# A change to a kernel

A Trainium2 kernel in raw Bass. Each change is traced through the code before it is run; then its result is given, and at the end why.

## The inputs

From the reference program:

~~~python
D_MODEL = 1024
BATCH = 1
SEQ = 512
DEPTH = 2
DEC_BATCH = 8
DEC_SEQ = 4
PAST_LEN = 4096
PAGE_SIZE = 128
D_MIX = 2 * D_MODEL
D_CONV = D_MIX // 2
D_SSD = D_MIX - D_CONV
SSD_HEAD_DIM = 64
SSD_HEADS = D_SSD // SSD_HEAD_DIM
SSD_GROUPS = 2
SSD_HEADS_PER_GROUP = SSD_HEADS // SSD_GROUPS
SSD_STATE = 128
SSD_CONV = 4
SSD_CHUNK = 128
SHORT_CONV = 3
D_XBC = D_SSD + 2 * SSD_GROUPS * SSD_STATE
D_IN_PROJ = 3 * D_CONV + D_SSD + D_XBC + SSD_HEADS
D_FF = 2816
N_EXPERTS = 8
TOP_K = 2
D_FF_EXPERT = D_FF // TOP_K
N_DENSE = (DEPTH + 1) // 2
N_MOE = DEPTH // 2
EPS = 1e-6
kernel_name = 'hymba_style_shortconv_ssd_hybrid_step'
~~~

The reference program's inputs, by name, type and shape:

~~~text
x_prompt: float32 [1, 512, 1024]
x_sample: float32 [8, 4, 1024]
c_prompt: float32 [1, 1024]
c_sample: float32 [8, 1024]
state_conva: float32 [2, 8, 2, 1024]
state_convb: float32 [2, 8, 3, 1536]
state_ssm: float32 [2, 8, 16, 64, 128]
ada_w: float32 [2, 1024, 6144]
ada_b: float32 [2, 6144]
norm_pre_mix: float32 [2, 1024]
norm_post_mix: float32 [2, 1024]
norm_pre_ffn: float32 [2, 1024]
norm_post_ffn: float32 [2, 1024]
w_in: float32 [2, 1024, 5648]
w_out: float32 [2, 2048, 1024]
conva_w: float32 [2, 3, 1024]
convb_w: float32 [2, 4, 1536]
convb_b: float32 [2, 1536]
dt_bias: float32 [2, 16]
a_log: float32 [2, 16]
d_skip: float32 [2, 16]
ssd_norm: float32 [2, 1024]
ffd_w_gate: float32 [1, 1024, 2816]
ffd_w_up: float32 [1, 1024, 2816]
ffd_w_down: float32 [1, 2816, 1024]
moe_router: float32 [1, 1024, 8]
moe_w_gate: float32 [1, 8, 1024, 1408]
moe_w_up: float32 [1, 8, 1024, 1408]
moe_w_down: float32 [1, 8, 1408, 1024]
~~~

## The kernel

This version passes the check below. Parts that the changes do not touch are left out, as marked.

~~~python
from contextlib import ExitStack
import numpy as np
import concourse.bass as bass
from concourse import mybir
ALU = mybir.AluOpType
ACT = mybir.ActivationFunctionType
F32 = mybir.dt.float32
F32R = mybir.dt.float32r
AX_X = mybir.AxisListType.X
P = 128
D = 1024
KT = D // P
SEQ = 512
NB, TS = 8, 4
NS = NB * TS
T = SEQ + NS
HALF = T // 2
DEPTH = 2
HEADS, HD, NST = 16, 64, 128
GROUPS = 2
GH = HEADS // GROUPS
GT = KT // GROUPS
CH = 128
NCH = SEQ // CH
XBC = 12
FT = 11
NE = 8
NEXP = (2, NE)
CAP = P
MAXU = (2 * T + NE * (CAP - 1)) // CAP
SLAB = KT * P
SLABMAX = FT * P
# ... lines 33 to 36 left out
SUP, ADA_FIRST, ADA_RING = 4, KT, 4
SUPT = 4 * SUP
EARLY, GAP = 0, 3
def columns(*fields):
    at, out = 0, {}
    for name, n in fields:
        out[name] = (at, at + n)
        at += n
    return out, at
PACK, NPACK = columns(("ada_b", MODS), ("pre_mix", KT), ("post_mix", KT), ("pre_ffn", KT), ("post_ffn", KT),
# ... lines 47 to 53 stand in the diff
RAWS, RING = 3, 4
RAW_COLS, RING_COLS = 4 * SLAB, 4 * 4 * P
HALF_CHUNK, D0, D1, REST = 5, 6, 7, 8
LOADS = (0, 1, 2, 3, 4, HALF_CHUNK, REST, D0, D1)
BUFFER = {0: 0, 1: 1, 2: 2, 3: 0, 4: 1, HALF_CHUNK: RAWS, REST: 2, D0: 0, D1: 1}
# ... lines 59 to 69 left out
GROUPS_OF = group_table()
# ... lines 71 to 80 left out
class Tally:
    def __init__(self, sem, engine):
        self.sem, self.engine, self.base, self.n = sem, engine, 0, 0
    def step(self, ins):
        ins.then_inc(self.sem, 1)
# ... lines 86 to 96 left out
def hybrid_decoder(nc, xT, cT, pack, const, count, w_router, s_conva, s_convb, s_ssm, w_ada, w_xbc, w_mix, w_out, w_gu0, w_dn0, w_gu1,
# ... lines 98 to 101 left out
    with ExitStack() as ctx:
        def sb(name, shape, dt=F32, where=ctx):
            return where.enter_context(nc.sbuf_tensor(name, shape, dt))
        def sem(name):
            return ctx.enter_context(nc.semaphore(name))
        with ExitStack() as over_pairs:
            wlr = sb("wlr", [P, RING, RING_COLS], F32R, over_pairs)
        raw = sb("raw", [P, 2, SLABMAX])
# ... lines 110 to 116 left out
        cond = sb("cond", [P, KT, 32])
# ... lines 118 to 125 left out
        h_hi = sb("h_hi", [P, KT, T], F32R)
        h_lo = sb("h_lo", [P, KT, T], F32R)
        xreg = sb("xreg", [P, KT * T])
# ... lines 129 to 131 left out
        with ExitStack() as other_mods:
            sb("beside_narrow", [P, 2 * KT * HEADS], F32, other_mods)
            adaw = sb("adaw", [P, ADA_RING, SUP * 512], F32, other_mods)
        with ExitStack() as mixer:
            ya_hi = sb("ya_hi", [P, KT, T], F32R, mixer)
            ya_lo = sb("ya_lo", [P, KT, T], F32R, mixer)
# ... lines 138 to 145 stand in the diff
            f = sb("f", [P, KT, T], F32, experts)
        with ExitStack() as routed:
            with ExitStack() as rows_out:
# ... lines 149 to 154 left out
            rawr = sb("rawr", [P, RAWS, RAW_COLS], F32, routed)
# ... lines 156 to 173 left out
        ps = ctx.enter_context(nc.psum_tensor("ps", [P, 8, 512], F32))
        def con(name):
            a, b = CONST[name]
            return cst[:, a:b]
# ... lines 178 to 187 left out
        def halves(v):
            return v.rearrange("p (a b) -> p a b", a=2)
# ... lines 190 to 193 left out
        ident, tri, ones = con("ident"), con("tri"), con("ones").to_broadcast([P, P])
# ... lines 195 to 204 left out
        S = view(xreg, 2048, GROUPS, GH * HD)
# ... lines 206 to 242 left out
        nar_t = gc_s
# ... lines 244 to 265 left out
        def raw_load(load, ns, width):
            to = raw_half if load == HALF_CHUNK else rawr[:, BUFFER[load], :]
            return to[:, 0:ns * width].rearrange("p (n c) -> p n c", n=ns)
        def raw_group(g):
            _, at, k0, kn, s0, ns = GROUPS_OF[g]
# ... lines 271 to 276 left out
        pr = view(tables, 1024, 5, NE)
        pm = view(tables, 1064, 5)
        rank = view(tables, 1072, 5, NE)
# ... lines 280 to 286 stand in the diff
        slabs_used = sem("slabs_used")
        taken = [sem("taken0"), sem("taken1")]
        ada_landed = [sem("ada_landed%d" % q) for q in range(ADA_FIRST)]
        ada_used = sem("ada_used")
        ada_out = sem("ada_out")
        cond_ready = sem("cond_ready")
        sq_ready, stat_done, rstd_ready = sem("sq_ready"), sem("stat_done"), sem("rstd_ready")
        smp_ready, t_ready, hhi_ready, h_ready = sem("smp_ready"), sem("t_ready"), sem("hhi_ready"), sem("h_ready")
        x_ready = sem("x_ready")
        act_steps, dve_steps = sem("act_steps"), sem("dve_steps")
        narhi_ready, nar_ready, nar_done, nar_taken = (sem("narhi_ready"), sem("nar_ready"), sem("nar_done"),
                                                       sem("nar_taken"))
        dt_done, dt_x, dt_e, dA_ready = sem("dt_done"), sem("dt_x"), sem("dt_e"), sem("dA_ready")
# ... lines 300 to 336 left out
        FIRST, USES = [], []
        pair = 0
        for L in range(DEPTH):
            FIRST.append({"xbc": pair, "mix": pair + N_XBC // 2, "outA": pair + (N_XBC + N_MIX) // 2,
                          "outB": pair + (N_XBC + N_MIX + KT) // 2, "exp": pair + (N_XBC + N_MIX) // 2 + KT})
            pair += LAYER_PAIRS
        def bank(s):
# ... lines 344 to 349 stand in the diff
        def ada_slot(M, k):
            if M == EARLY:
# ... lines 352 to 358 stand in the diff
        block = ctx.enter_context(nc.Block())
# ... lines 360 to 377 stand in the diff
                with sp.Fori(0, KT) as i:
                    load_pair(i + first["outA"], lambda s: w_out[L, i * 2 + s], SLAB)
                def expert(u, e):
                    with sp.Fori(0, FT) as j:
                        load_pair(u * EP + j + first["exp"], lambda s: w_gu0[e, j * 2 + s], SLAB)
# ... lines 383 to 387 left out
                else:
                    def load(u, e, i, first=False):
                        from_load, of_last = before_load(i)
                        split = last_group(from_load) + 1
                        if not first:
                            sp.wait_ge(grp_split, u * NGRP + (split if of_last else split + NGRP))
                            if i == D0:
                                sp.sem_inc(load_now, 1)
                        if i < HALF_CHUNK:
                            src = w_gu1[e, 4 * i:4 * i + 4]
                        elif i == HALF_CHUNK:
                            src = w_gu1[e, 4 * i:4 * i + 2]
                        elif i == REST:
                            src = w_dn1[e, 0:KT, :, SLAB:SLABMAX]
                        else:
                            src = w_dn1[e, 4 * (i - D0):4 * (i - D0) + 4, :, 0:SLAB]
                        sp.dma_start(raw_load(i, src.shape[0], src.shape[2]), src.rearrange("n p c -> p n c")
                                     ).then_inc(slot_in[BUFFER[i]], 16)
                    sp.wait_ge(x_ready, (2 * L + 1) * KT)
                    for i in LOADS[:RAWS]:
                        load(0, 0, i, True)
                    for c in range(NCH + 1):
                        rows = CH if c < NCH else NS
                        sp.wait_ge(rows_ready, c + 1)
                        sp.dma_start(h_rows[c * CH:c * CH + rows, :], htok[0:rows, c, :]).then_inc(h_out, 16)
                    for i in LOADS[RAWS:]:
                        load(0, 0, i)
                    sp.wait_ge(table_ready, 1)
                    n = sp.value_load(units[0:1, 0:1], min_val=2, max_val=MAXU)
                    with sp.Fori(1, n) as u:
                        e = sp.value_load(units[0:1, bass.ds(u + 1, 1)], min_val=0, max_val=NE - 1)
                        for i in LOADS:
                            load(u, e, i)
                            if i == 3:
                                sp.wait_ge(y_taken, u * 2 + 2)
                                sp.dma_start(y_rows[u], yu[:, :]).then_inc(y_stored, 16)
                    sp.wait_ge(y_end, 2)
                    sp.dma_start(y_rows[n], yu[:, :]).then_inc(y_last, 16)
            for k in range(0, KT, 2):
                sp.wait_ge(x_ready, (DEPTH * 2 - 1) * KT + k + 2)
                sp.dma_start(yT[:, k * T:(k + 2) * T], xreg[:, k * T:(k + 2) * T]).then_inc(y_out, 16)
            sp.wait_ge(y_out, 16 * (KT // 2))
        @block.gpsimd
        def _(pool):
            def ada_load(M, ks):
                for k in ks:
                    to, landed, _ = ada_slot(M, k)
                    if M != EARLY:
# ... lines 436 to 441 stand in the diff
                    pool.wait_ge(x_ready, 2 * KT * L)
                    pool.dma_start(x_spill, xreg[:, :]).then_inc(spill_out, 16)
                pool.dma_start(win_in_b, s_convb[L]).then_inc(win_landed, 16)
                pool.dma_start(win_in_a, s_conva[L]).then_inc(win_landed, 16)
                ada_load(3 * L + 1, range(ADA_RING))
# ... lines 447 to 449 left out
                nc.gpsimd.tensor_copy(usa[:, :, :, 0:2], win_in_a.rearrange("p (k b t) -> p k b t", k=KT, b=NB)
                                      ).then_inc(windows_in, 1)
                pool.wait_ge(h_ready, (2 * L + 1) * KT)
# ... lines 453 to 459 stand in the diff
                    pool.wait_ge(chunk_pe, i + (KT * L + 1))
                    for j in range(GT):
                        nc.gpsimd.tensor_copy(x_st[j], mix[:, (i % 2) * GT + j, bass.ds((i // 2) * CH, CH)])
                    nc.gpsimd.tensor_copy(B_st, mix[:, i % 2 + B0, bass.ds((i // 2) * CH, CH)])
                    nc.gpsimd.tensor_copy(dA_st, dA[:, i // 2, bass.ds((i % 2) * GH, GH)]).then_inc(staged, 1)
                    pool.wait_ge(chunk_act, i * 2 + (1 + 2 * KT * L))
                    nc.gpsimd.tensor_tensor(Ce, Ce, mix[:, i % 2 + C0, bass.ds((i // 2) * CH, CH)].unsqueeze(
                        1).broadcast_to([P, GH, CH]), ALU.mult).then_inc(chunk_Ce, 1)
# ... lines 468 to 475 left out
                pool.dma_start(o_sp[L], xreg[:, 2048:3072]).then_inc(state_out, 16)
# ... lines 477 to 484 left out
                pool.dma_start(o_bp[L], nbp.rearrange("p k t -> p (k t)")).then_inc(windows_out, 16)
                pool.wait_ge(stat_done, NORMS * L + GATE + 2)
# ... lines 487 to 495 stand in the diff
                    pool.wait_ge(zero_made, 1)
                    pool.dma_start(iota, count).then_inc(iota_in, 16)
                    for i in range(MAXU + 1):
                        pool.wait_ge(slabs_used, (FIRST[0]["exp"] + i) * 2 + PRIME)
# ... lines 500 to 509 left out
                def fetch_results(s, c):
                    rows = CH if c < NCH else NS
                    nc.gpsimd.indirect_dma_start(
                        y_got_tile(s, c)[0:rows], None, y_rows.rearrange("n p d -> (n p) d"),
                        bass.IndirectOffsetOnAxis(ap=y_row[0:rows, s, c:c + 1], axis=0)).then_inc(y_got[s][c], 16)
# ... lines 515 to 533 left out
        def _(act):
            st = Tally(act_steps, act)
            def hi(m, s, cols, where=None):
                src, landed, value = where or (raw[:, s, :], raw_landed[s], m * 16 + 16)
                act.wait_ge(landed, value)
                act.wait_ge(slabs_used, m * 2 + (s + 1))
                nc.scalar.copy(whi[:, s, 0:cols], src[:, 0:cols]).then_inc(hi_split, 1)
            def used(m, s):
                act.wait_ge(slabs_used, m * 2 + (s + 1 + PRIME))
# ... lines 543 to 545 left out
            def make_rstd(idx, n, to):
# ... lines 547 to 549 left out
                st.step(nc.scalar.activation(halves(to), sums(idx % NORMS), ACT.Ln, scale=1.0 / n, bias=con("eps")))
                st.settle()
                nc.scalar.activation(to, to, ACT.Exp, scale=-0.5).then_inc(rstd_ready, 1)
            def modulate(L, nth, shift):
                act.wait_ge(smp_ready, 2 * L + nth + 1)
# ... lines 555 to 561 stand in the diff
                    nc.scalar.copy(h_hi[:, k, 0:SEQ], sq[:, k, 0:SEQ]).then_inc(hhi_ready, 1)
                scaled = []
                for k in range(KT):
                    act.wait_ge(t_ready, base + k + 1)
                    st.step(nc.scalar.activation(sq[:, k, 0:SEQ], sq[:, k, 0:SEQ], ACT.Identity,
                                                 scale=coef[:, k, 0:1], bias=mod[:, L, k + shift, 0:1]))
                    scaled.append(st.base + st.n)
# ... lines 569 to 578 stand in the diff
                with act.Fori(0, KT) as k:
# ... lines 580 to 587 stand in the diff
                nc.scalar.activation(sp_e, sp_e, ACT.Exp).then_inc(dt_e, 1)
                act.wait_ge(dt_x, 2 * L + 2)
                nc.scalar.activation(sp_l, sp_t, ACT.Ln).then_inc(dt_e, 1)
                load_silu()
                with act.Fori(0, N_XBC // 2) as i:
                    for s in range(2):
# ... lines 594 to 596 left out
                        nc.scalar.copy(halves(ub[:, 3:3 + T]), bank(s)).then_inc(taken[s], 1)
# ... lines 598 to 609 left out
                with act.Fori(0, KT) as i:
                    mA, mB = i * 2 + first["mix"], i * 2 + (first["mix"] + 1)
                    used(mA, 0)
                    nc.scalar.copy(halves(gc_s), bank(0)).then_inc(taken[0], 1)
# ... lines 614 to 621 left out
                    nc.scalar.copy(ya_hi[:, i, :], ya_f).then_inc(yahi_ready, 1)
                    hi(mB + 1, 0, SLAB)
                    used(mB, 1)
                    nc.scalar.copy(halves(mix[:, i + XBC, :]), bank(1)).then_inc(taken[1], 1)
                    hi(mB + 1, 1, SLAB)
                act.wait_ge(taken[1], first["outA"] + 1)
# ... lines 628 to 633 left out
                def first_half(i, s):
# ... lines 635 to 638 left out
                    nc.scalar.copy(halves(x[:, i * 2 + s, :]), bank(s)).then_inc(taken[s], 1)
# ... lines 640 to 699 left out
                else:
# ... lines 701 to 784 left out
                    for i, c in enumerate(LAST_ORDER):
                        rows = CH if c < NCH else NS
                        if i % 2 == 0:
                            nc.scalar.activation(y_got_tile(1, c)[0:rows], y_got_tile(1, c)[0:rows], ACT.Copy,
                                                 scale=ssq[0:rows, c:c + 1]).then_inc(y_normed, 1)
                    continue
                for k in range(KT):
                    act.wait_ge(taken[k % 2], first["exp"] + EP * NEXP[0] - (N_DOWN // 2) + k // 2 + 2)
# ... lines 793 to 795 left out
        def _(dve):
            st = Tally(dve_steps, dve)
            v = nc.vector
            def lo(m, s, cols, where=None):
                dve.wait_ge(hi_split, m * 2 + (s + 1))
                src = where[0] if where else raw[:, s, :]
                v.tensor_tensor(wlo[:, s, 0:cols], src[:, 0:cols], whi[:, s, 0:cols].bitcast(F32), ALU.subtract
                                ).then_inc(lo_split, 1)
            def used(m, s):
                dve.wait_ge(slabs_used, m * 2 + (s + 1 + PRIME))
# ... lines 806 to 821 left out
            def modulate(L, nth, idx, gain, shift, scale):
                if nth or L:
                    dve.wait_ge(x_ready, (2 * L + nth) * KT)
# ... lines 825 to 829 left out
                base = (2 * L + nth)
                with dve.Fori(0, KT) as k:
                    v.tensor_tensor(sq[:, k, 0:SEQ], x[:, k, 0:SEQ], rstd[:, 0:SEQ], ALU.mult).then_inc(t_ready, 1)
                dve.wait_ge(hhi_ready, base * (KT + 1) + 1)
# ... lines 834 to 843 stand in the diff
                                    ).then_inc(h_ready, 1)
# ... lines 845 to 852 stand in the diff
                times_rstd_samples(src)
                link(v.tensor_tensor(x[:, :, SEQ:T], smp, old[:, :, SEQ:T], ALU.add))
                made = []
                for k in range(KT + 1):
# ... lines 857 to 859 left out
                    if k:
                        dve.wait_ge(dve_steps, made[k - 1])
                        v.scalar_tensor_tensor(x[:, k - 1, 0:SEQ], scaled[:, k - 1, 0:SEQ], coef[:, k - 1, 0:1],
                                               old[:, k - 1, 0:SEQ], ALU.mult, ALU.add).then_inc(x_ready, 1)
            def convolve(weights, taps, i, windows, tails, bias, before):
# ... lines 865 to 870 left out
                for j in range(taps):
# ... lines 872 to 876 left out
                    else:
                        st.settle()
                        st.step(v.scalar_tensor_tensor(acc[:, 0:SEQ], a_p, w, acc[:, 0:SEQ], ALU.mult, ALU.add))
                        last = v.scalar_tensor_tensor(seqs(acc[:, SEQ:T]), a_s, w, seqs(acc[:, SEQ:T]), ALU.mult,
# ... lines 881 to 884 left out
            dve.sem_inc(lo_split, PRIME)
            dve.sem_inc(taken[0], 1)
            dve.sem_inc(taken[1], 1)
# ... lines 888 to 896 stand in the diff
                if M:
                    dve.wait_ge(ada_out, M)
                st.step(v.transpose(modT[:, :, :], ps[:, mod_bank(M), :].rearrange("p (t b) -> p t b", t=SUPT)))
                st.settle()
                v.tensor_tensor(mod[:, L, t:t + SUPT, :], modT[:, :, 0:NM], over(prm(L, "ada_b")[:, t:t + SUPT], NM),
                                ALU.add).then_inc(ada_out, 1)
            ada_take(EARLY)
            for L in range(DEPTH):
                first = FIRST[L]
                dve.wait_ge(ada_out, 3 * L + 1)
                if L == 0:
# ... lines 908 to 913 stand in the diff
                dve.wait_ge(dt_done, L + 1)
                bias = prm(L, "dt_bias").unsqueeze(1).broadcast_to([P, NCH, HEADS])
                st.step(v.tensor_tensor(sp_x[:, 0:NCH, :], ps[:, 5, 0:64].rearrange("p (c h) -> p c h", c=NCH), bias,
# ... lines 917 to 931 left out
                v.tensor_tensor(dA_s[0:NS], dA[0:NS, NCH:NCH + 1, :].broadcast_to([NS, NB, HEADS]),
                                over(con("in_seq")[0:NS], HEADS), ALU.mult).then_inc(dA_ready, 1)
                dve.wait_ge(windows_in, 2 * (L + 1))
                for part in range(2):
                    with dve.Fori(0, N_XBC // 4) as i:
                        outer = st.enter(i, 2 * 9)
                        for s in range(2):
                            t = i * 2 + (s + part * (N_XBC // 2))
                            m = i + (first["xbc"] + part * (N_XBC // 4))
                            dve.wait_ge(taken[s], m + 2)
                            convolve(prm(L, "convb"), 4, t, usb, nbp, prm(L, "convb_b")[:, bass.ds(t, 1)],
# ... lines 943 to 949 stand in the diff
                dve.wait_ge(cum_done, L + 1)
                st.step(v.tensor_copy(cum[:, 0:NCH, :], ps[:, 7, 0:64].rearrange("p (c h) -> p c h", c=NCH)))
                link(v.tensor_copy(cum[0:NS, NCH, :], ps[0:NS, 7, 128:144]))
# ... lines 953 to 978 left out
                with dve.Fori(0, KT) as i:
# ... lines 980 to 998 left out
                    v.tensor_tensor(E, E, cbm.unsqueeze(1).broadcast_to([P, GH, CH]), ALU.mult).then_inc(chunk_G, 1)
# ... lines 1000 to 1022 left out
                    for j in range(GT):
                        y = mix[:, (i % 2) * GT + j, bass.ds(c * CH, CH)]
                        ins = v.scalar_tensor_tensor(y, y, prm(L, "d_skip")[:, bass.ds((i % 2) * GT + j, 1)],
# ... lines 1026 to 1028 left out
                    ins.then_inc(units_free, 1)
# ... lines 1030 to 1046 left out
                for k in range(KT + 1):
# ... lines 1048 to 1053 left out
                    if k:
                        dve.wait_ge(ybhi_ready, KT * L + k)
                        v.tensor_tensor(h_lo[:, k - 1, :], yb_t[(k - 1) % 2], h_hi[:, k - 1, :].bitcast(F32),
                                        ALU.subtract).then_inc(yb_ready, 1)
                        if k % 2 == 0:
                            lo(first["outA"] + 3 + (k - 1) // 4, (k // 2 - 1) % 2, SLAB)
                for s in range(2):
                    dve.wait_ge(taken[s], first["outB"] + 1)
                def second_half(i, ahead):
                    for s in range(2):
# ... lines 1064 to 1066 left out
                        if ahead:
                            lo(i + (first["outB"] + 1), s, SLAB)
                with dve.Fori(0, KT // 2 - 1) as i:
# ... lines 1070 to 1077 stand in the diff
                if L:
                    dve.wait_ge(h_ready, (2 * L + 2) * KT)
                    narrow_take(L, 1)
# ... lines 1081 to 1091 left out
                    v.tensor_tensor(pr, pr, over(pm, NE), ALU.subtract).then_inc(router_x, 1)
# ... lines 1093 to 1096 left out
                    before = con("before").rearrange("p (e j) -> p e j", e=NE)
# ... lines 1098 to 1201 left out
                else:
# ... lines 1203 to 1253 left out
                    for i, c in enumerate(LAST_ORDER):
                        rows = CH if c < NCH else NS
# ... lines 1256 to 1272 left out
                    for k in range(KT):
                        dve.wait_ge(y_turned, k + 2)
                        v.scalar_tensor_tensor(x[:, k, 0:SEQ], ps[:, (k + 1) % KT, :], coef[:, k, 0:1], x[:, k, 0:SEQ],
                                               ALU.mult, ALU.add).then_inc(x_ready, 1)
# ... lines 1277 to 1283 stand in the diff
                for k in range(kt):
                    if tile:
                        pe.wait_ge(tile[0], tile[1] + k + 1)
                    for a in (a_hi, a_lo):
                        for half in range(2):
# ... lines 1289 to 1294 stand in the diff
                        ins = mm(ps[:, 2 * s + half, 0:HALF], wlo[:, s, k * P:(k + 1) * P],
                                 a_hi[:, k, half * HALF:(half + 1) * HALF], start=False, stop=(k == kt - 1))
# ... lines 1297 to 1303 stand in the diff
                    for r in range(SUP):
                        ins = mm(ps[32 * r:32 * r + 32, mod_bank(M), :].rearrange("p (t c) -> p t c", t=SUPT),
                                 cond[:, k, :], at.rearrange("p (t c) -> p t c", t=SUPT)[:, :, 32 * r:32 * r + 32],
                                 start=(k == 0), stop=(k == KT - 1))
                    ins.then_inc(ada_used, 1)
            def sums_of(L, idx, src, ks, base):
                to = sums(idx)
                for n, k in enumerate(ks):
                    pe.wait_ge(sq_ready, 5 * KT * L + base + n + 1)
                    for half in range(2):
# ... lines 1314 to 1351 stand in the diff
                mm(ps[:, 7, 64:128], ones, dA_p, start=True, stop=True)
                mm(ps[0:NS, 7, 128:144], con("tri_seq")[0:NS], dA[0:NS, NCH, :], start=True, stop=True)
                mm(ps[0:NS, 7, 144:160], con("same_seq")[0:NS], dA[0:NS, NCH, :], start=True, stop=True)
                mm(ps[:, 7, 160:288], con("ones")[0:NS].to_broadcast([NS, P]), dA_s[0:NS].rearrange("p b h -> p (b h)"), start=True, stop=True
# ... lines 1356 to 1362 stand in the diff
                    nc.tensor.transpose(ps[0:NS, 6, g * P:(g + 1) * P], mix[:, B0 + g, SEQ:T], ident)
                for g in range(GROUPS):
                    mm(ps[0:NS, 6, 256 + NS * g:256 + NS * (g + 1)], mix[:, B0 + g, SEQ:T], mix[:, C0 + g, SEQ:T],
                       start=True, stop=True)
                for h in range(HEADS):
                    ins = mm(ps[:, 7, NS * h:NS * (h + 1)], dA[0:NS, NCH, h:h + 1].to_broadcast([NS, P]),
                             con("tri_seq")[0:NS], start=True, stop=True)
                ins.then_inc(smp_pe, 1)
                pe.wait_ge(smp_G, L + 1)
                for h in range(HEADS):
                    a = HD * (h % 2)
                    ins = mm(ps[a:a + HD, 6, (h // 2) * NS:(h // 2 + 1) * NS], xdt_s[0:NS, h * HD:(h + 1) * HD],
                             E_s[0:NS, h, :], start=True, stop=True)
                ins.then_inc(smp_y, 1)
                if L == 0:
                    pe.sem_inc(chunk_pe, 1)
                with pe.Fori(0, NCH) as c:
                    for g in range(GROUPS):
# ... lines 1381 to 1394 left out
                        for h in range(GH):
                            ins = mm(ps[:, 4 + h // 4, (h % 4) * CH:(h % 4 + 1) * CH],
                                     dA_st[:, h:h + 1].to_broadcast([P, P]), tri, start=True, stop=True)
                        ins.then_inc(chunk_pe, 1)
# ... lines 1399 to 1402 left out
                        for h in range(GH):
                            a = HD * (h % 2)
                            to = ps[a:a + HD, 7, (h // 2) * CH:(h // 2 + 1) * CH]
                            mm(to, xdt[:, h * HD:(h + 1) * HD], E[:, h, :], start=True, stop=False)
                            mm(to, S[:, g, h * HD:(h + 1) * HD], Ce[:, h, :], start=False, stop=True)
                        mm(ps[:, 6, :], Bt, xe, start=True, stop=True).then_inc(chunk_y, 1)
                        for gg in range(GROUPS):
                            ins = mm(ps[:, 4 + gg, :], Bm[0:NS, gg * NST:(gg + 1) * NST],
                                     xe_s[0:NS, gg * GH * HD:(gg + 1) * GH * HD], start=True, stop=True)
                        ins.then_inc(seq_pe, 1)
# ... lines 1413 to 1423 left out
                slab(first["outB"], 0, KT, h_hi, h_lo, (yb_ready, KT * L))
                slab(first["outB"], 1, KT, h_hi, h_lo)
                with pe.Fori(1, KT // 2) as i:
                    for s in range(2):
# ... lines 1428 to 1442 stand in the diff
                            for s in range(2):
                                pe.wait_ge(hid_ready, e * FT + (FT + 1))
# ... lines 1445 to 1450 stand in the diff
                    if c >= 2:
                        pe.wait_ge(rows_ready, c - 1)
                    for k in range(KT):
                        ins = nc.tensor.transpose(
                            ps[0:rows, 2 * (c % 2) + k // 4, (k % 4) * P:(k % 4 + 1) * P],
                            sq[:, k, c * CH:(c + 1) * CH] if c < NCH else smp[:, k, :], ident)
                    ins.then_inc(tok_turned, 1)
# ... lines 1458 to 1465 left out
                for j in range(2 * (NCH + 1)):
                    c = j % (NCH + 1)
                    rows = CH if c < NCH else NS
                    ins = mm(ps[:, 7, 256:256 + MAXU], in_place[0:rows, j, :], in_unit[0:rows, j, :], start=(j == 0),
                             stop=(j == 2 * NCH + 1))
                ins.then_inc(row_made, 1)
                def turn_rows(value):
                    pe.wait_ge(xu_in, value)
                    for k in range(KT):
                        ins = nc.tensor.transpose(ps[:, 4 + k // 4, (k % 4) * P:(k % 4 + 1) * P],
                                                  xu[:, k * P:(k + 1) * P], ident)
                    ins.then_inc(xu_turned, 1)
# ... lines 1478 to 1484 left out
                def group(u, g):
                    chunk, _, k0, kn, _, ns = GROUPS_OF[g]
                    pe.wait_ge(grp_split, u * NGRP + (NGRP + g + 1))
                    if chunk < NCHUNK:
                        a_hi, a_lo, last = hu_hi, hu_lo, KT - 1
                        if g == 0:
                            pe.wait_ge(hu_lo_ready, u + 1)
                    else:
                        a_hi, a_lo, last = hid_r_hi, hid_r_lo, FT - 1
# ... lines 1494 to 1497 left out
                    to = ps[:, chunk % 4, 0:ns * P]
                    for kk in range(kn):
                        k = k0 + kk
                        for m, (a, w) in enumerate(((a_hi, w_hi), (a_hi, w_lo), (a_lo, w_hi))):
                            ins = mm(to, a[:, k, :], w[:, kk].rearrange("p s c -> p (s c)"), start=(k + m == 0),
                                     stop=(k == last and m == 2))
                    ins.then_inc(grp_used, 1)
                def turn_hidden(u, c):
                    pe.wait_ge(made, u * NCHUNK + (NCHUNK + c + 1))
                    pe.wait_ge(hidr_lo, u * NCHUNK + (c + 1))
                    for j in range(min(2, FT - 2 * c)):
                        ins = nc.tensor.transpose(ps[:, 6 + c % 2, j * P:(j + 1) * P], hidf[:, c % 2, j * P:(j + 1) * P],
# ... lines 1510 to 1527 left out
                def turn_y(c, k):
                    rows = CH if c < NCH else NS
                    to = ps[:, (k + 1) % KT, c * CH:(c + 1) * CH] if c < NCH else ps[:, 0, k * NS:(k + 1) * NS]
                    return nc.tensor.transpose(to, y_got_tile(1, c)[0:rows, k * P:(k + 1) * P], ident[0:rows, 0:rows])
                pe.wait_ge(y_end, 2)
                for i, c in enumerate(LAST_ORDER):
                    pe.wait_ge(y_normed_v if i % 2 else y_normed, i // 2 + 1)
                    for k in range(KT):
                        if (i, k) == (1, KT - 1):
                            pe.wait_ge(smp_taken, 1)
                        ins = turn_y(c, k)
                        if c == NCH - 1 or (c == NCH and k == KT - 1):
                            ins.then_inc(y_turned, 1)
def kernel(**inputs):
# ... lines 1542 to 1557 left out
    for L in range(DEPTH):
        cols = [by_feature(a["ada_b"][L]), by_feature(a["norm_pre_mix"][L]), by_feature(a["norm_post_mix"][L]),
# ... lines 1560 to 1564 left out
                np.broadcast_to(a["dt_bias"][L], (P, HEADS)), np.broadcast_to(a["a_log"][L], (P, HEADS))]
        pack += [c.reshape(P, -1) for c in cols]
    s, q = np.arange(P)[:, None], np.arange(P)[None, :]
    s2, q2 = s, np.arange(NS)[None, :]
# ... lines 1569 to 1575 stand in the diff
    ff = a["ffd_w_gate"].shape[-1] // 2
    def gate_up(wg, wu):
        g, u = tiles(wg), tiles(wu)
        return np.stack([g, u], 2).reshape(g.shape[0], -1, P, D)
# ... lines 1580 to 1615 left out
    def rows(v, n, tile):
# ... lines 1617 to 1624 left out
~~~

## The check

Each version is built for the chip and then run in the instruction-level simulator with its race detector on. The run must end, and the outputs must be finite and agree with the reference within bounds. A version can fail by a data race, a semaphore race, a deadlock, NaN or inf, wrong values, a read of memory that it has not written, or a refusal by the build. The simulator fills memory that was never written with NaN and refuses most reads of bytes that still belong to an earlier tile.

## Change 1, to the kernel above

~~~diff
--- before.py
+++ after.py
@@ -47,7 +47,7 @@
                       ("conva", 3 * KT), ("convb", 4 * XBC), ("convb_b", XBC), ("ssd_norm", KT), ("d_skip", KT),
                       ("w_dt", KT * HEADS), ("dt_bias", HEADS), ("a_log", HEADS))
 CONST, NCONST = columns(("tri", P), ("ident", P), ("ones", 1), ("tri_seq", NS), ("same_seq", NS), ("in_seq", NB),
-                        ("eps", 1), ("before", NE * NE))
+                        ("eps", 1), ("before", NE * NE), ("fold16", HEADS), ("fold8", NE))
 N_XBC, N_MIX, N_GU, N_DOWN = XBC, 4 * KT, 2 * FT, KT
 EP = (N_GU + N_DOWN) // 2
 LAYER_PAIRS = (N_XBC + N_MIX + 2 * KT) // 2 + NEXP[0] * EP
@@ -138,8 +138,7 @@
             mix = sb("mix", [P, XBC + KT, T], F32, mixer)
             usa = sb("usa", [P, KT, NB, 2 + TS], F32, mixer)
         with ExitStack() as narrow:
-            nar_hi = sb("nar_hi", [P, KT * HEADS], F32R, narrow)
-            nar_lo = sb("nar_lo", [P, KT * HEADS], F32R, narrow)
+            nar = sb("nar", [P, 2 * KT * HEADS], F32R, narrow)
         with ExitStack() as experts:
             hid_hi = sb("hid_hi", [P, FT, T], F32R, experts)
             hid_lo = sb("hid_lo", [P, FT, T], F32R, experts)
@@ -280,7 +279,7 @@
         cmp = view(tables, 1152, 5, NE, NE)
         cmq = view(tables, 1472, 5, NE, NE)
         PRIME = 2
-        params_in, x_in = sem("params_in"), sem("x_in")
+        cond_in, params_in, x_in = sem("cond_in"), sem("params_in"), sem("x_in")
         raw_landed = [sem("raw_landed0"), sem("raw_landed1")]
         hi_split = sem("hi_split")
         lo_split = sem("lo_split")
@@ -344,6 +343,8 @@
             return ps[:, 2 * s:2 * s + 2, 0:HALF]
         def narrow_of(L, nth):
             return {(0, 0): (prm(0, "w_dt"), 1), (1, 0): (prm(1, "w_dt"), 2), (1, 1): (router[:, :], 3)}.get((L, nth))
+        def narrow_parts(w):
+            return nar[:, 0:2 * w.shape[-1]].rearrange("p (k a n) -> p k a n", k=KT, a=2)
         NORMS = 6
         PRE_MIX, GATE, POST_MIX, PRE_FFN, POST_FFN = 0, 1, 3, 4, 5
         SQ = {PRE_MIX: 0, GATE: 8, POST_MIX: 16, PRE_FFN: 24, POST_FFN: 32}
@@ -352,7 +353,7 @@
                 return adaw0[:, k, :], ada_landed[k], 16
             return adaw[:, k % ADA_RING, :], ada_landed[k % ADA_RING], 16 + 16 * (2 * (M - 1) + k // ADA_RING + 1)
         def mod_bank(M):
-            return 4 if M % 3 == 2 else 6
+            return 4 if M == 2 else 6
         def sums(idx):
             b = 4 + 2 * (idx % 2)
             return ps[:, b:b + 2, 0:HALF]
@@ -360,18 +361,24 @@
         LAST_ORDER = (NCH, *range(NCH))
         @block.sync
         def _(sp):
-            sp.dma_start(cond[:, :, :].rearrange("p k b -> p (k b)"), cT).then_inc(params_in, 16)
+            sp.dma_start(cond[:, :, :].rearrange("p k b -> p (k b)"), cT).then_inc(cond_in, 16)
+            sp.dma_start(xreg[:, :], xT).then_inc(x_in, 16)
             sp.dma_start(cst[:, :], const).then_inc(params_in, 16)
             sp.dma_start(par[:, :, :].rearrange("p l n -> p (l n)"), pack).then_inc(params_in, 16)
             sp.dma_start(router[:, :], w_router).then_inc(params_in, 16)
-            sp.dma_start(xreg[:, :], xT).then_inc(x_in, 16)
+            def load_slab(m, s, src, cols):
+                sp.wait_ge(lo_split, m * 2 + s + 1)
+                sp.dma_start(raw[:, s, 0:cols], src).then_inc(raw_landed[s], 16)
             def load_pair(m, src, cols):
                 for s in range(2):
-                    sp.wait_ge(lo_split, m * 2 + s + 1)
-                    sp.dma_start(raw[:, s, 0:cols], src(s)).then_inc(raw_landed[s], 16)
+                    load_slab(m, s, src(s), cols)
             for L in range(DEPTH):
                 first = FIRST[L]
-                with sp.Fori(0, N_XBC // 2) as i:
+                if L == 0:
+                    load_slab(0, 0, w_xbc[L, 0], SLAB)
+                    sp.wait_ge(ada_landed[KT - 2], 16)
+                    load_slab(0, 1, w_xbc[L, 1], SLAB)
+                with sp.Fori(0 if L else 1, N_XBC // 2) as i:
                     load_pair(i + first["xbc"], lambda s: w_xbc[L, i * 2 + s], SLAB)
                 with sp.Fori(0, N_MIX // 2) as i:
                     load_pair(i + first["mix"], lambda s: w_mix[L, i * 2 + s], SLAB)
@@ -436,6 +443,7 @@
                         pool.wait_ge(ada_used, KT * M + k - ADA_RING + 1)
                     pool.dma_start(to.rearrange("p (n c) -> p n c", n=SUP),
                                    w_ada[SUP * M:SUP * (M + 1), k].rearrange("n p c -> p n c")).then_inc(landed, 16)
+            pool.wait_ge(x_in, 16)
             ada_load(EARLY, range(KT))
             for L in range(DEPTH):
                 if L:
@@ -453,7 +461,8 @@
                 for g in range(GROUPS):
                     pool.dma_start(S0[:, g, :], s_ssm[L, 0, g]).then_inc(seq_in[g], 16)
                 ada_load(3 * L + 1, range(ADA_RING, KT))
-                ada_load(3 * L + 2, range(KT))
+                if L == 0:
+                    ada_load(3 * L + 2, range(KT))
                 pool.wait_ge(xbc_ready, XBC * (L + 1) + 1)
                 pool.wait_ge(dA_ready, L + 1)
                 with pool.Fori(0, KT) as i:
@@ -487,9 +496,8 @@
                 if L:
                     pool.wait_ge(spill_out, 16 * L)
                 pool.dma_start(z.rearrange("p k t -> p (k t)"), x_spill if L else xT).then_inc(x_back, 16)
-                if L == 0:
-                    pool.wait_ge(slabs_used, FIRST[0]["outB"] * 2 + PRIME)
-                    ada_load(GAP, range(KT))
+                pool.wait_ge(slabs_used, FIRST[L]["outB"] * 2 + PRIME)
+                ada_load(GAP if L == 0 else 3 * L + 2, range(KT))
                 pool.wait_ge(windows_out, 64 * (L + 1))
                 if L == 0:
                     nc.gpsimd.memset(zeros, 0.0).then_inc(zero_made, 1)
@@ -555,7 +563,8 @@
                 nc.scalar.copy(h_hi[:, :, SEQ:T], smp).then_inc(hhi_ready, 1)
                 if narrow_of(L, nth):
                     w, _ = narrow_of(L, nth)
-                    nc.scalar.copy(nar_hi[:, 0:w.shape[-1]], w).then_inc(narhi_ready, 1)
+                    nc.scalar.copy(narrow_parts(w)[:, :, 0, :], w.rearrange("p (k n) -> p k n", k=KT)
+                                   ).then_inc(narhi_ready, 1)
                 base = (2 * L + nth) * KT
                 def upper(k):
                     act.wait_ge(act_steps, scaled[k])
@@ -569,10 +578,8 @@
                     if k:
                         upper(k - 1)
                 upper(KT - 1)
-            act.wait_ge(params_in, 64)
+            act.wait_ge(cond_in, 16)
             nc.scalar.activation(cond[:, :, :], cond[:, :, :], ACT.Silu).then_inc(cond_ready, 1)
-            for s in range(2):
-                hi(0, s, SLAB)
             act.wait_ge(x_in, 16)
             for L in range(DEPTH):
                 first = FIRST[L]
@@ -580,8 +587,14 @@
                     if L:
                         act.wait_ge(x_ready, k + (2 * KT * L - KT + 1))
                     nc.scalar.activation(sq[:, k, :], x[:, k, :], ACT.Square).then_inc(sq_ready, 1)
+                if L == 0:
+                    act.wait_ge(params_in, 48)
                 make_rstd(NORMS * L + PRE_MIX, D, rstd)
+                if L == 0:
+                    hi(0, 0, SLAB)
                 modulate(L, 0, 0)
+                if L == 0:
+                    hi(0, 1, SLAB)
                 act.wait_ge(dt_x, 2 * L + 1)
                 st.step(nc.scalar.activation(expA, prm(L, "a_log"), ACT.Exp))
                 st.settle()
@@ -834,10 +847,10 @@
                 link(v.tensor_tensor(h_lo[:, :, SEQ:T], smp, h_hi[:, :, SEQ:T].bitcast(F32), ALU.subtract))
                 if narrow_of(L, nth):
                     w, count = narrow_of(L, nth)
-                    n = w.shape[-1]
+                    parts = narrow_parts(w)
                     dve.wait_ge(narhi_ready, count)
-                    v.tensor_tensor(nar_lo[:, 0:n], w, nar_hi[:, 0:n].bitcast(F32), ALU.subtract
-                                    ).then_inc(nar_ready, 1)
+                    v.tensor_tensor(parts[:, :, 1, :], w.rearrange("p (k n) -> p k n", k=KT), parts[:, :, 0, :].bitcast(F32),
+                                    ALU.subtract).then_inc(nar_ready, 1)
                 with dve.Fori(0, KT) as k:
                     dve.wait_ge(hhi_ready, k + (base * (KT + 1) + 2))
                     v.tensor_tensor(h_lo[:, k, 0:SEQ], sq[:, k, 0:SEQ], h_hi[:, k, 0:SEQ].bitcast(F32), ALU.subtract
@@ -845,8 +858,8 @@
             def narrow_take(L, nth):
                 w, count = narrow_of(L, nth)
                 dve.wait_ge(nar_done, count)
-                v.tensor_copy(halves(nar_t[0:w.shape[-1] // KT]), ps[0:w.shape[-1] // KT, 4:6, 0:HALF]
-                              ).then_inc(nar_taken, 1)
+                n2 = 2 * w.shape[-1] // KT
+                v.tensor_copy(halves(nar_t[0:n2]), ps[0:n2, 4:6, 0:HALF]).then_inc(nar_taken, 1)
             def residual(L, idx, gain, gate, src, old, scaled):
                 coefficients(L, gain, gate, False)
                 dve.wait_ge(rstd_ready, NORMS * L + idx + 1)
@@ -888,9 +901,8 @@
             dve.sem_inc(conv_done, 1)
             dve.sem_inc(xbc_ready, 1)
             dve.sem_inc(hid_ready, 1)
-            for s in range(2):
-                lo(0, s, SLAB)
-            dve.wait_ge(params_in, 64)
+            dve.wait_ge(params_in, 48)
+            lo(0, 0, SLAB)
             def ada_take(M):
                 L, t = M // 3, M % 3 * SUPT
                 dve.wait_ge(ada_used, KT * (M + 1))
@@ -908,6 +920,8 @@
                     dve.wait_ge(x_in, 16)
                 modulate(L, 0, PRE_MIX, "pre_mix", 0, 1)
                 dve.wait_ge(h_ready, (2 * L + 1) * KT)
+                if L == 0:
+                    lo(0, 1, SLAB)
                 narrow_take(L, 0)
                 link(v.memset(ub[:, 0:3], 0.0))
                 link(v.memset(sp_x, 0.0))
@@ -943,7 +957,8 @@
                                      lambda: dve.wait_ge(xbc_ready, t + (XBC * L + 1)))
                             lo(m + 1, s, SLAB)
                     st.leave(outer, N_XBC // 4)
-                    ada_take(3 * L + 1 + part)
+                    if L == 0 or part == 0:
+                        ada_take(3 * L + 1 + part)
                 if L:
                     dve.wait_ge(spill_out, 16 * L)
                 link(v.memset(wend, 0.0))
@@ -1070,8 +1085,10 @@
                     second_half(i, True)
                 second_half(KT // 2 - 1, L == 0)
                 dve.wait_ge(x_back, 16 * (L + 1))
-                dve.wait_ge(ada_out, 3 * L + 3)
+                dve.wait_ge(ada_out, 3 * L + (3 if L == 0 else 2))
                 residual(L, POST_MIX, "post_mix", 2, x, z, sq)
+                if L:
+                    ada_take(3 * L + 2)
                 modulate(L, 1, PRE_FFN, "pre_ffn", 3, 4)
                 if L == 0:
                     ada_take(GAP)
@@ -1277,7 +1294,7 @@
         @block.tensor
         def _(pe):
             mm = nc.tensor.matmul
-            def slab(m, s, kt, a_hi, a_lo, tile=None):
+            def slab(m, s, kt, a_hi, a_lo, tile=None, beside=None):
                 pe.wait_ge(hi_split, m * 2 + (s + 1))
                 pe.wait_ge(taken[s], m + 1)
                 n = 0
@@ -1289,6 +1306,8 @@
                             mm(ps[:, 2 * s + half, 0:HALF], whi[:, s, k * P:(k + 1) * P],
                                a[:, k, half * HALF:(half + 1) * HALF], start=(n < 2), stop=False)
                             n += 1
+                    if beside:
+                        beside(k)
                 pe.wait_ge(lo_split, m * 2 + (s + 1 + PRIME))
                 for k in range(kt):
                     for half in range(2):
@@ -1297,7 +1316,7 @@
                 ins.then_inc(slabs_used, 1)
             def ada_pieces(M, ks):
                 if M and 0 in ks:
-                    pe.wait_ge(ada_out, M - 1 if M % 3 == 2 else M)
+                    pe.wait_ge(ada_out, M - 1 if M == 2 else M)
                 for k in ks:
                     at, landed, value = ada_slot(M, k)
                     pe.wait_ge(landed, value)
@@ -1314,38 +1333,45 @@
                         ins = mm(to[:, half, :], ones, src(k)[:, half * HALF:(half + 1) * HALF], start=(n == 0),
                                  stop=(n == len(ks) - 1))
                 ins.then_inc(stat_done, 1)
+            def project(L, nth, k):
+                w, count = narrow_of(L, nth)
+                n2 = 2 * w.shape[-1] // KT
+                if k == 0:
+                    pe.wait_ge(nar_ready, count)
+                pe.wait_ge(h_ready, (2 * L + nth) * KT + k + 1)
+                for m, a in enumerate((h_hi, h_lo)):
+                    for half in range(2):
+                        ins = mm(ps[0:n2, 4 + half, 0:HALF], nar[:, n2 * k:n2 * (k + 1)],
+                                 a[:, k, half * HALF:(half + 1) * HALF], start=(k + m == 0), stop=(k == KT - 1 and m == 1))
+                if k == KT - 1:
+                    ins.then_inc(nar_done, 1)
             def by_token(L, nth, to):
                 w, count = narrow_of(L, nth)
                 n = w.shape[-1] // KT
-                pe.wait_ge(nar_ready, count)
-                for k in range(KT):
-                    pe.wait_ge(h_ready, (2 * L + nth) * KT + k + 1)
-                    for m, (w, a) in enumerate(((nar_hi, h_hi), (nar_hi, h_lo), (nar_lo, h_hi))):
-                        for half in range(2):
-                            ins = mm(ps[0:n, 4 + half, 0:HALF], w[:, n * k:n * (k + 1)],
-                                     a[:, k, half * HALF:(half + 1) * HALF], start=(k + m == 0),
-                                     stop=(k == KT - 1 and m == 2))
-                ins.then_inc(nar_done, 1)
+                fold = con("fold8" if nth else "fold16")[0:2 * n]
                 pe.wait_ge(nar_taken, count)
-                for c in range(NCH + 1):
-                    rows = CH if c < NCH else NS
-                    ins = mm(to[0:rows, n * c:n * (c + 1)], nar_t[0:n, c * CH:c * CH + rows], ident[0:n, 0:n],
-                             start=True, stop=True)
-                return ins
+                for c in range(NCH):
+                    mm(to[:, n * c:n * (c + 1)], nar_t[0:2 * n, c * CH:(c + 1) * CH], fold, start=True, stop=True)
+                return mm(to[0:NS, n * NCH:n * (NCH + 1)], nar_t[0:2 * n, SEQ:T], fold, start=True, stop=True)
             pe.sem_inc(slabs_used, PRIME)
             pe.wait_ge(cond_ready, 1)
+            pe.wait_ge(params_in, 48)
             sums_of(0, PRE_MIX, lambda k: sq[:, k, :], range(KT), SQ[PRE_MIX])
             ada_pieces(EARLY, range(KT))
             for L in range(DEPTH):
                 first = FIRST[L]
                 if L:
                     sums_of(L, PRE_MIX, lambda k: sq[:, k, :], range(KT), SQ[PRE_MIX])
-                by_token(L, 0, ps[:, 5, :]).then_inc(dt_done, 1)
                 for i in range(N_XBC // 2):
                     for s in range(2):
-                        slab(i + first["xbc"], s, KT, h_hi, h_lo)
+                        if (i, s) == (0, 0):
+                            slab(first["xbc"], 0, KT, h_hi, h_lo, (h_ready, 2 * L * KT), lambda k: project(L, 0, k))
+                            by_token(L, 0, ps[:, 5, :]).then_inc(dt_done, 1)
+                        else:
+                            slab(i + first["xbc"], s, KT, h_hi, h_lo)
                         at = (i % 3) * 3 + 2 * s
-                        ada_pieces(3 * L + 1 + i // 3, range(at, min(at + 2 - s, KT)))
+                        if L == 0 or i < 3:
+                            ada_pieces(3 * L + 1 + i // 3, range(at, min(at + 2 - s, KT)))
                 pe.wait_ge(dA_ready, L + 1)
                 dA_p = dA[:, 0:NCH, :].rearrange("p c h -> p (c h)")
                 mm(ps[:, 7, 0:64], tri, dA_p, start=True, stop=True)
@@ -1356,7 +1382,7 @@
                    ).then_inc(cum_done, 1)
                 pe.wait_ge(xbc_ready, XBC * (L + 1) + 1)
                 pe.wait_ge(cum_e, L + 1)
-                pe.wait_ge(ada_out, 3 * L + 3)
+                pe.wait_ge(ada_out, 3 * L + (3 if L == 0 else 2))
                 for k in range(KT):
                     nc.tensor.transpose(ps[0:NS, 4 + k // GT, (k % GT) * P:(k % GT + 1) * P], mix[:, k, SEQ:T], ident)
                 for g in range(GROUPS):
@@ -1428,15 +1454,16 @@
                         slab(i + first["outB"], s, KT, h_hi, h_lo)
                 sums_of(L, POST_MIX, lambda k: sq[:, k, :], range(KT), SQ[POST_MIX])
                 pe.wait_ge(rstd_ready, NORMS * L + POST_MIX + 1)
-                if L == 0:
-                    ada_pieces(GAP, range(KT // 2))
+                ada_pieces(*((GAP, range(KT // 2)) if L == 0 else (3 * L + 2, range(KT))))
                 sums_of(L, PRE_FFN, lambda k: sq[:, k, :], range(KT), SQ[PRE_FFN])
                 if L == 0:
                     ada_pieces(GAP, range(KT // 2, KT))
-                    pe.wait_ge(h_ready, 2 * KT)
-                    with pe.Fori(0, NEXP[0]) as e:
+                    for e in range(NEXP[0]):
                         m0 = e * EP + first["exp"]
-                        with pe.Fori(0, FT) as j:
+                        if e == 0:
+                            slab(m0, 0, KT, h_hi, h_lo, (h_ready, KT))
+                            slab(m0, 1, KT, h_hi, h_lo)
+                        with pe.Fori(0 if e else 1, FT) as j:
                             slab(m0 + j, 0, KT, h_hi, h_lo)
                             slab(m0 + j, 1, KT, h_hi, h_lo)
                         with pe.Fori(0, N_DOWN // 2) as j:
@@ -1445,6 +1472,8 @@
                                 slab(m0 + FT + j, s, FT, hid_hi, hid_lo)
                     sums_of(L, POST_FFN, lambda k: sq[:, k, :], range(KT), SQ[POST_FFN])
                     continue
+                for k in range(KT):
+                    project(L, 1, k)
                 by_token(L, 1, ps[:, 7, :]).then_inc(logits_done, 1)
                 for c in range(NCH + 1):
                     rows = CH if c < NCH else NS
@@ -1569,7 +1598,8 @@
     e2 = np.arange(NE)
     const = [(s <= q), (s == q), np.ones((P, 1)), (s2 // TS == q2 // TS) & (s2 <= q2), (s2 // TS == q2 // TS),
              (s // TS == np.arange(NB)[None, :]), np.full((P, 1), EPS),
-             np.broadcast_to((e2[None, :] < e2[:, None]).reshape(1, -1), (P, NE * NE))]
+             np.broadcast_to((e2[None, :] < e2[:, None]).reshape(1, -1), (P, NE * NE)),
+             (s % HEADS == np.arange(HEADS)[None, :]), (s % NE == e2[None, :])]
     count = np.ascontiguousarray(np.broadcast_to(np.arange(CAP, dtype=np.float32), (P, CAP)))
     w_in = tiles(a["w_in"][:, :, :w_dt0])
     c = KT
~~~

### Trace

1. Hunks in order.
- CONST gains `fold16` and `fold8`: 24 columns, 96 bytes per partition.
- `nar_hi` and `nar_lo` become one `nar` of `2 * KT * HEADS` columns, the same bytes.
- New semaphore `cond_in`; `params_in` now ends at 48.
- New `narrow_parts`. `mod_bank` gives 4 only for M=2, so M=5 moves to bank 6.
- sync: x is loaded second, and slab (0,1) waits for `ada_landed[6]`.
- gpsimd: `x_in` is waited first. M=5 is loaded after the outA slabs of layer 1 instead of in its xbc phase.
- scalar: split of `nar`; `hi(0,0)` moves after `make_rstd`, `hi(0,1)` after `modulate`.
- vector: the low part goes into `nar`. `narrow_take` takes 2n rows. `lo(0,0)` and `lo(0,1)` move. `ada_take(5)` moves between `residual` and `modulate(1,1)`, and the `ada_out` wait falls from 6 to 5.
- tensor: `beside`, `project` and a folded `by_token`; M=5 pieces after POST_MIX sums; the first expert slab reads h tile by tile.
- Host constants: two fold matrices.

2. Do the folded projections give the right sums? For w_dt, n=16 and n2=32. Feature tile k has 16 high columns then 16 low ones, so `nar[:, 32k:32k+32]` yields rows 0-15 (high) and 16-31 (low) in banks 4 and 5. `fold16[0:32]` has a one where s % 16 == q, adding rows q and q+16. The router has n2=16 and `fold8[0:16]`. The low-by-low product is an extra small term. The host list ends with the two matrices in CONST order. Output for c=4 ends at column 80 of bank 5. The values are right.

3. Can the start deadlock? sync sends cond, x, cst, par and router, then slab (0,0), which waits for `lo_split` 1; vector primes it to 2. gpsimd needs only `x_in` for the EARLY loads, so `ada_landed[6]` reaches 16 and slab (0,1) goes out. scalar does Silu and the squares; tensor has `cond_ready` and `params_in` 48, and sums; scalar makes rstd, then `hi(0,0)` with `slabs_used` primed to 2. vector's `lo(0,0)` brings `lo_split` to 3, then EARLY is taken and `modulate` runs. No cycle.

4. Does tensor's first slab wait in a circle with `narrow_take`? Slab (0,0) takes `h_ready` 1 to 8, and `project` at k=0 needs `nar_ready` 1, which vector gives before its h_lo loop. `nar_done` rises at k=7, and the low pass needs `lo_split` 3, already there. `by_token` needs `nar_taken` 1; vector first does `lo(0,1)`, needing `hi_split` 2, which scalar gives after `modulate` with no wait on `by_token`. For i=1, sync waits for `lo_split` 3 and 4, both reached. This closes.

5. Are the projection's banks free? `project` uses banks 4 and 5 while the slab uses 0 and 1, so the open groups share no bank. PRE_MIX sums are in banks 4-5 for idx 0, and h is made from rstd, read from them before `h_ready`. Closed.

6. M=5 counts. Each ring semaphore has one EARLY landing plus two for each of M=1..4, which is nine. `ada_slot(5,0)` asks for 16+16*(8+0+1)=160, the tenth. Load k=4 asks `ada_used` for 40+4-4+1=41, the first M=5 piece, issued by tensor after `rstd_ready`. `ada_pieces(5)` waits for `ada_out` 5, given by `ada_take(4)`. Bank 6 held POST_MIX sums (idx 3), whose reader signals `rstd_ready`, and PRE_FFN sums use 4 and 5. Counts and bank close.

7. Which mod columns does M=5 fill? `t = M % 3 * SUPT` is 32, so tiles 32-47, fields 4 and 5. `residual` at POST_MIX uses field 2 (M=4), covered by the wait for 5. `modulate(L, 1, PRE_FFN, "pre_ffn", 3, 4)` uses scale field 4, tiles 32-39, exactly what `ada_take(5)` writes.

8. What orders that read after the write? The last instruction of `ada_take` is `v.tensor_tensor(mod[:, L, t:t + SUPT, :], ...).then_inc(ada_out, 1)`, raising `ada_out` from 5 to 6. It is not a `st.step`, so a `st.settle()` right after it does not cover it. The previous code had `dve.wait_ge(ada_out, 3 * L + 3)`, which is 6, before `residual`. The new line asks only for 5 and stands before `ada_take(5)`. After it comes `modulate`, whose printed wait is `x_ready` for 24, raised by instructions older than the mod write. An rstd wait there would not help: tensor's PRE_FFN sums depend on scalar's squares of x, not on `ada_out` 6. EARLY differs, since `dve.wait_ge(ada_out, 3 * L + 1)` follows it.

9. Could vector program order be enough? In "VectorE: DVE Perf Modes" the Trainium skill states that the drain between vector instructions does not make a same-engine read after write safe, and that AWS's compiler treats one as needing a semaphore. The kernel settles inside `ada_take` between transpose and add for the same kind of reason. The coefficient lines are left out; no printed wait reaches 6. The suspicion stands: a read of `mod` fields unordered with their write.

10. A second place: the memory of `adaw` while M=5 is live. `adaw` is 32 KiB, from 1 KiB above the common base to 33 KiB. Loading begins after `slabs_used` passes outA, so ya_hi and ya_lo are dead. The far end is looser: sync fills `rawr` (48 KiB, in the `routed` group opened at the same point) after only `sp.wait_ge(x_ready, (2 * L + 1) * KT)`, 24. `residual` raises `x_ready` once it has rstd, and never waits for `ada_used` 48. Hence tensor may still be reading `adaw`, and gpsimd still filling slots for k=4..7, when the DMA writes `rawr`. The previous code finished M=5 in the xbc phase.

11. Do the two overlap? Lines 149 to 154, just before `rawr`, are left out, so its start is not fixed. `rawr` must avoid `nar` at the base, but any start below 33 KiB above the base overlaps `adaw`. This is a likely second race, not proven.

12. Remaining places. In layer 0, hid is written only from slab results, which tensor issues after the GAP pieces. `slab(m0, 0, ..., (h_ready, KT))` asks for 9 to 16, all tiles. Layer 1 `project(1,1,k)` asks `nar_ready` 3 and `h_ready` 25 to 32. These close.

13. Weighing: start-up, folding and counters hold. The M=5 move lost the wait for `ada_out` 6 before vector reads the scale, and probably also exposes `adaw` to the routed loads. Both are unordered accesses to the same SBUF bytes, which the race detector would be expected to report before any output is compared. The forecast is a data race in layer 1, with hidden coefficient lines the main way out.

Verdict before the run: it fails with a data race (chance of passing: 22 in 100).

### Result

The version failed with a data race.

~~~text
RaceCondition: Single-core race (core 0)
WRITE(rawr) without proper synchronization with prior op READ(adaw) which is PE instruction #10053, but this WRITE is only synchronized with PE instructions through #10044. The current op is SDMA packets on HWDGE queue of SP (qSPDynamicHW) engines 0,1,2,3,4,5,6,7,8,9,10,11,12,13,14,15 (#185 on engine 0).
Prior Instruction I-10310 :  PE Matmult wait:S[ada_landed2]>=160 out=[dt.float32@ps_set+3072:[[4096, 32], [1, 512]]] in=[dt.float32@adaw_set+4096:[[8192, 128], [128, 16], [1, 32]], dt.float32@cond_set+64:[[256, 128], [1, 32]]] start_tensor_calc=False stop_tensor_calc=False tile_size=(128, 32) tile_position=(0, 0) 
Current Instruction I-344 :  SP DMACopy wait:S[x_ready]>=24 out=[dt.float32@rawr_set:[[12288, 128], [1024, 4], [1, 1024]]] in=[dt.float32@w_gu1_set:[[1024, 128], [131072, 4], [1, 1024]]] queue=qSPDynamicHW mode=Copy oob_is_err=True cce_op=AluOpType.bypass single_packet=False ant_dge_precooked=True  update:S[slot_in0]+=16
~~~

## Trying a fix

Step 10 found it: SP I-344 fills `rawr` after only `x_ready` 24, while PE I-10310 reads `adaw` after `ada_landed2` 160. The routed loads must wait for `ada_used` 48. Step 8's scale read also needs `ada_out` 6, so vector gets that wait too.

~~~diff
--- before.py
+++ after.py
@@ -412,4 +412,5 @@
                                      ).then_inc(slot_in[BUFFER[i]], 16)
                     sp.wait_ge(x_ready, (2 * L + 1) * KT)
+                    sp.wait_ge(ada_used, KT * (3 * L + 3))
                     for i in LOADS[:RAWS]:
                         load(0, 0, i, True)
@@ -1090,4 +1091,5 @@
                 if L:
                     ada_take(3 * L + 2)
+                    dve.wait_ge(ada_out, 3 * L + 3)
                 modulate(L, 1, PRE_FFN, "pre_ffn", 3, 4)
                 if L == 0:
~~~

`ada_used` reaches 48 only with the last M=5 piece, so every read of `adaw`, and every load before it, precedes the first `rawr` write. Those pieces need nothing from sync's routed loads, and vector's wait for 6 follows its own increment, so no circle arises. Later writers of the region likely follow `tok_turned`, which tensor raises after the pieces. Left-out buffers in the same bytes, or a fault hidden in layer 1, are the remaining risk. Chance of passing: 86 in 100.

The patched version passed the check.

The pass confirms that waiting for `ada_used` 48 before the first routed loads removes the reported race and adds no deadlock; the patched version was not run on a chip. It cures the fault and keeps M=5 in its new place, giving up the overlap of those first loads with the M=5 pieces. No run tested vector's wait for `ada_out` 6 alone, so its need rests on left-out coefficient lines and is not proven.

## Why change 1 failed

The deciding rule is that a DMA may write bytes which the tensor engine reads through an earlier buffer only when semaphore waits order it after the last of those reads. The Trainium skill ("Trainium Architecture — The Big Picture") says that engines synchronize only through semaphores and calls unsynced access to the same memory a real hazard, so a chip could meet this fault too. Before the change, vector's wait ahead of `residual` followed the whole of M=5, and so `x_ready` did too.

The trace in hindsight. The forecast was right, but its leading cause, the `mod` read of steps 8 and 9, is not the pair reported; step 10 found that one. Step 11 left the overlap open because the lines before `rawr` are left out, and the message settles it. The `mod` doubt rests on left-out coefficient lines and stays open: the message does not test it, and the patched version adds its wait together with the other one. In step 7 the word "exactly" is wrong: `ada_take(5)` writes tiles 32-47, and the scale read of tiles 32-39 covers only a part of them. The recounted values 160, 41, 24 and 48 hold.

To carry over. When work on a buffer that shares bytes with a later buffer is moved to a later phase, check that the first write to the later buffer is still ordered after the last read and the last write of the shared bytes through the old one.
